# A change to a kernel

A Trainium2 kernel in raw Bass. Each change is traced through the code before it is run; then its result is given, and at the end why.

## The inputs

From the reference program:

~~~python
D_MODEL = 1024
BATCH = 1
SEQ = 256
DEPTH = 2
GRID_W = 64
CTX_LEN = 256
MIX_WIDTH = D_MODEL
N_BRANCH = 3
EPS = 1e-6
ROPE_THETA = 10000.0
SSD_HEAD_DIM = 64
SSD_HEADS = MIX_WIDTH // SSD_HEAD_DIM
SSD_GROUPS = 4
SSD_HPG = SSD_HEADS // SSD_GROUPS
SSD_STATE = 128
SSD_CONV = 5
SSD_CHUNK = 128
SSD_CONV_DIM = MIX_WIDTH + 2 * SSD_GROUPS * SSD_STATE
SSD_PROJ = MIX_WIDTH + SSD_CONV_DIM + 2 * SSD_HEADS
RWKV_HEAD_DIM = 64
RWKV_HEADS = MIX_WIDTH // RWKV_HEAD_DIM
RWKV_DECAY_LORA = 64
RWKV_AAA_LORA = 64
RWKV_GATE_LORA = 128
RWKV_GN_EPS = 64e-5
RWKV_PROJ = 3 * MIX_WIDTH + RWKV_DECAY_LORA + RWKV_AAA_LORA + RWKV_GATE_LORA
RWKV_SPLITS = [MIX_WIDTH, 2 * MIX_WIDTH, 3 * MIX_WIDTH, 3 * MIX_WIDTH + RWKV_DECAY_LORA, 3 * MIX_WIDTH + RWKV_DECAY_LORA + RWKV_AAA_LORA]
NA_HEAD_DIM = 64
NA_HEADS = MIX_WIDTH // NA_HEAD_DIM
NA_ROWS = 8
NA_COLS = 16
NA_QBLK = 16
NA_PROJ = 3 * MIX_WIDTH
GATE_PROJ = N_BRANCH * D_MODEL
MOE_GROUPS = 4
MOE_EXPERTS_PER_GROUP = 4
~~~

The reference program's inputs, by name, type and shape:

~~~text
x: float32 [1, 256, 1024]
c: float32 [1, 1024]
ctx: float32 [1, 256, 1024]
c_ctx: float32 [1024]
w_mod: float32 [2, 1024, 6144]
b_mod: float32 [2, 6144]
norm1_w: float32 [2, 1024]
norm2_w: float32 [2, 1024]
w_in: float32 [2, 1024, 12576]
ssd_conv_w: float32 [2, 5, 2048]
ssd_conv_b: float32 [2, 2048]
ssd_dt_bias: float32 [2, 2, 16]
ssd_a_log: float32 [2, 2, 16]
ssd_d: float32 [2, 16]
ssd_norm_w: float32 [2, 1024]
rwkv_mu: float32 [2, 3328]
rwkv_w0: float32 [2, 2, 1024]
rwkv_w2: float32 [2, 2, 64, 1024]
rwkv_a0: float32 [2, 2, 1024]
rwkv_a2: float32 [2, 2, 64, 1024]
rwkv_g2: float32 [2, 128, 1024]
rwkv_k_k: float32 [2, 1024]
rwkv_k_a: float32 [2, 1024]
rwkv_r_k: float32 [2, 16, 64]
rwkv_ln_w: float32 [2, 1024]
rwkv_ln_b: float32 [2, 1024]
na_rpb: float32 [2, 16, 15, 31]
w_branch: float32 [2, 3, 1024, 1024]
w_out: float32 [2, 1024, 1024]
moe_w_group: float32 [2, 1024, 4]
moe_b_group: float32 [2, 4]
moe_w_expert: float32 [2, 1024, 16]
moe_b_expert: float32 [2, 16]
moe_w_gate: float32 [2, 16, 1024, 768]
moe_w_up: float32 [2, 16, 1024, 768]
moe_w_down: float32 [2, 16, 768, 1024]
final_norm_w: float32 [1024]
~~~

## The kernel

This version passes the check below. Parts that the changes do not touch are left out, as marked.

~~~python
from collections import namedtuple
from contextlib import ExitStack, contextmanager
import numpy as np
import concourse.bass as bass
from concourse import mybir
F32 = mybir.dt.float32
ALU = mybir.AluOpType
ACT = mybir.ActivationFunctionType
AX = mybir.AxisListType
P = 128
D = 1024
KT = D // P
LC = 256
TT = 512
NT = TT // P
# ... lines 16 to 22 left out
HT = HID // P
C_Z, C_XBC, C_DT, C_R, C_WA, C_G, C_Q, C_V, C_GATE = 0, 1024, 3072, 3104, 6176, 6304, 6432, 8480, 9504
# ... lines 25 to 32 left out
        CONSTS[name] = (at, n)
        at += n
    return at
# ... lines 36 to 42 stand in the diff
    for name, n in [("norm1", 8), ("norm2", 8), ("b_mod", 48), ("conv_b", 16), ("conv_w", 80),
                    ("ssd_d", 8), ("ssd_norm", 8), ("mu_wa", 1), ("mu_g", 1)]:
        COLS[name] = (at, n)
# ... lines 46 to 50 left out
def constants():
    c = np.zeros((P, N_CONST), np.float32)
    def put(name, a):
        at, n = CONSTS[name]
        c[:, at:at + n] = a.reshape(P, n)
# ... lines 56 to 76 left out
    before = (j[:, None] < j[None]).astype(np.float32)
    bd = {n: (j[:, None] // n == j[None] // n).astype(np.float32) for n in (16, 32, 64)}
    eye64 = np.eye(64, dtype=np.float32)
    put("gmask", np.tile(np.stack([np.concatenate([s, s + eye64], 1) for s in (before, before.T)], 1), (2, 1, 1)))
    put("amask16", np.tile(np.stack([s * bd[16] for s in (before.T, before)], 1), (2, 1, 1)))
    put("eye64", np.tile(eye64, (2, 1)))
    put("bd16", np.tile(bd[16], (2, 1)))
    put("off32", np.tile(bd[32] - bd[16], (2, 1)))
    put("off64", np.tile(bd[64] - bd[32], (2, 1)))
    put("scan", np.tile((np.arange(TT) % 64 > 0).astype(np.float32), (P, 1)))
    put("ssdmask", np.stack([np.where(s + eye > 0, 0.0, NEG) for s in (up, up.T)], 1))
    col = np.arange(64)
    first = np.clip(col - 8, 0, 48)
    ok = (col[None] >= first[:, None]) & (col[None] < first[:, None] + 16)
# ... lines 91 to 96 stand in the diff
        self.eng, self.sem, self.base, self.per, self.n = eng, sem, turn * per if per else 0, per, before
        self.before = before
    def put(self, ins):
        ins.then_inc(self.sem, 1)
        self.n += 1
    def settle(self):
        self.eng.wait_ge(self.sem, self.base + self.n)
    def do(self, ins):
        self.put(ins)
# ... lines 106 to 110 left out
def phase(nc, names):
    _phase[0] += 1
    with ExitStack() as st:
        sems = namedtuple("Semaphores", names)(*(st.enter_context(nc.semaphore(f"{n}_{_phase[0]}")) for n in names.split()))
        yield sems
        for s in sems:
            nc.sync.sem_clear(s)
        nc.all_engine_barrier()
def const(k, name):
    at, n = CONSTS[name]
    return k.const[:, at:at + n]
def col(k, name, j=0, n=1):
    at, _ = COLS[name]
# ... lines 124 to 127 left out
def slab_parts(k, plan, h):
    kind, w, arg = plan
    wv = w.rearrange("(kt p) c -> p kt c", p=P)
    if kind == "plain":
        return [(k.ring[:, h], wv[:, :, arg + 512 * h:arg + 512 * h + 512])]
    wb = k.d.w_branch[k.layer, arg].rearrange("(kt p) c -> p kt c", p=P)
    at = C_GATE + D * arg + 256 * h
    return [(merge_slab(k, h)[:, 0], wv[:, :, at:at + 256]), (merge_slab(k, h)[:, 1], wb[:, :, 256 * h:256 * h + 256])]
def merge_slab(k, h):
    return k.ring[:, h].rearrange("p kt c -> p (kt c)").rearrange("p (w kt c) -> p w kt c", w=2, kt=KT)
def take_first_slabs(k, sp, loaded, amount):
    plan = k.plans.pop(0)
    if not k.asked:
        for h in range(2):
            for dst, src in slab_parts(k, plan, h):
                sp.dma_start(dst, src).then_inc(k.first[h], 16)
    k.n_first += 16 * len(slab_parts(k, plan, 0))
    k.asked = False
    for h in range(2):
        sp.wait_ge(k.first[h], k.n_first)
        sp.sem_inc(loaded[h], amount)
def ask_next_slabs(k, sp, frees):
    if not k.plans:
        return
    for h in range(2):
        sp.wait_ge(*frees[h])
        for dst, src in slab_parts(k, k.plans[0], h):
            sp.dma_start(dst, src).then_inc(k.first[h], 16)
    k.asked = True
def load_slabs(k, sp, s, w, col0, turns):
    wv = w.rearrange("(kt p) c -> p kt c", p=P)
    loaded, free = (s.loaded0, s.loaded1), (s.slab_free0, s.slab_free1)
    take_first_slabs(k, sp, loaded, 16)
    if turns > 1:
        with sp.Fori(0, turns - 1) as it:
            for h in range(2):
                sp.wait_ge(free[h], it + 1)
                sp.dma_start(k.ring[:, h], wv[:, :, bass.ds(it * 1024 + (col0 + 1024 + 512 * h), 512)]).then_inc(loaded[h], 16)
    ask_next_slabs(k, sp, [(free[h], turns) for h in range(2)])
def multiply_slabs(pe, nc, s, ring, rhs, banks, turns):
    loaded, free = (s.loaded0, s.loaded1), (s.slab_free0, s.slab_free1)
    with pe.Fori(0, turns) as it:
        for h in range(2):
            pe.wait_ge(loaded[h], it * 16 + 16)
            for j in range(4):
                pe.wait_ge(s.bank_free, it * 8 + (4 * h + j + 1))
                for kt in range(KT):
                    mm = nc.tensor.matmul(banks[j % len(banks)], ring[:, h, kt, P * j:P * j + P], rhs[:, kt],
                                          start=kt == 0, stop=kt == KT - 1)
                mm.then_inc(s.tile_done, 1)
            pe.wait_ge(s.tile_done, it * 8 + (4 * h + 4))
# ... lines 179 to 221 stand in the diff
            for c in range(2):
                do.do(nc.vector.tensor_tensor(k.mod[:, :, c], pm[:, :, c], b, ALU.add))
# ... lines 224 to 227 left out
def norm(k, src, dst, t0, mode):
    nc, l = k.nc, k.layer
    n = TT - t0
    with ExitStack() as st:
        s = st.enter_context(phase(nc, "square square_used sum root inv scaled moved"))
# ... lines 233 to 236 left out
        block = st.enter_context(nc.Block())
        if mode == 1:
            @block.sync
            def _(sp):
                k.stream.begin(sp)
        @block.scalar
        def _(act):
            for m in range(KT):
                if m >= 2:
                    act.wait_ge(s.square_used, m - 1)
                nc.scalar.activation(sq[:, m % 2, t0:], src[:, m, t0:], ACT.Square).then_inc(s.square, 1)
# ... lines 248 to 259 left out
        def _(pe):
            for m in range(KT):
                pe.wait_ge(s.square, m + 1)
                nc.tensor.matmul(k.bank[0][:, 0:n], const(k, "ones"), sq[:, m % 2, t0:],
                                 start=m == 0, stop=m == KT - 1).then_inc(s.square_used, 1)
        @block.vector
        def _(v):
# ... lines 267 to 271 left out
            each = 2 - t0 // LC
# ... lines 273 to 280 left out
def project(k, w, col0, tiles, dst, t0=0):
# ... lines 282 to 284 left out
        block = st.enter_context(nc.Block())
# ... lines 286 to 288 left out
        def _(sp):
            load_slabs(k, sp, s, w, col0, turns)
        @block.tensor
        def _(pe):
            multiply_slabs(pe, nc, s, k.ring, k.h[:, :, t0:], banks, turns)
        @block.scalar
        def _(act):
            act.sem_inc(s.bank_free, 4)
            with act.Fori(0, turns) as it:
                for j in range(8):
                    act.wait_ge(s.tile_done, it * 8 + (j + 1))
                    nc.scalar.activation(dst[:, bass.ds(it * 8 + j, 1), t0:], three(banks[j % 4], 1), ACT.Copy)\
                        .then_inc(s.bank_free, 1)
def merge(k, b, src, t0):
# ... lines 303 to 305 left out
    with ExitStack() as st:
        s = st.enter_context(phase(nc, "loaded0 loaded1 slab_free gate_done proj_done gate_free sig_done added"))
        sg = st.enter_context(nc.sbuf_tensor(f"sg{l}{b}", [P, 2, TT], F32))
        block = st.enter_context(nc.Block())
        n = TT - t0
        turns = KT // 4
        slab = lambda h: merge_slab(k, h)
        @block.sync
        def _(sp):
            take_first_slabs(k, sp, (s.loaded0, s.loaded1), 32)
            for it in range(1, turns):
                for h in range(2):
                    sp.wait_ge(s.slab_free, 2 * it + h - 1)
                    loaded, at = (s.loaded0, s.loaded1)[h], 512 * it + 256 * h
                    sp.dma_start(slab(h)[:, 0], wg[:, :, C_GATE + D * b + at:C_GATE + D * b + at + 256]).then_inc(loaded, 16)
                    sp.dma_start(slab(h)[:, 1], wb[:, :, at:at + 256]).then_inc(loaded, 16)
            ask_next_slabs(k, sp, [(s.slab_free, 2 * turns - 1), (s.slab_free, 2 * turns)])
# ... lines 323 to 341 left out
        def _(act):
            act.sem_inc(s.gate_free, 2)
            with act.Fori(0, turns) as it:
                for t in range(4):
                    act.wait_ge(s.gate_done, it * 4 + (t + 1))
                    act.wait_ge(s.gate_free, it * 4 + (t + 1))
                    nc.scalar.activation(sg[:, t % 2, t0:], k.bank[t % 2][:, 0:n], ACT.Sigmoid).then_inc(s.sig_done, 1)
        @block.vector
        def _(v):
            with v.Fori(0, turns) as it:
                for t in range(4):
                    v.wait_ge(s.sig_done, it * 4 + (t + 1))
                    v.wait_ge(s.proj_done, it * 4 + (t + 1))
                    dst = k.acc[:, bass.ds(it * 4 + t, 1), t0:]
# ... lines 356 to 366 left out
        block = st.enter_context(nc.Block())
        banks = [b[:, t0:] for b in k.bank[0:4]]
        @block.sync
        def _(sp):
            load_slabs(k, sp, s, k.d.w_out[l], 0, 1)
        @block.tensor
        def _(pe):
            multiply_slabs(pe, nc, s, k.ring, k.acc[:, :, t0:], banks, 1)
        @block.vector
        def _(v):
            add_gated(nc, v, s, k, banks, 16, t0)
def add_gated(nc, v, s, k, banks, at, t0):
    v.sem_inc(s.bank_free, 4)
    for m in range(KT):
        v.wait_ge(s.tile_done, m + 1)
        for c in range(t0 // LC, 2):
            ins = nc.vector.scalar_tensor_tensor(k.x[:, m, LC * c:LC * c + LC], banks[m % 4][:, LC * c - t0:LC * c - t0 + LC],
                                                 k.mod[:, at + m, c:c + 1], k.x[:, m, LC * c:LC * c + LC], ALU.mult, ALU.add)
        ins.then_inc(s.bank_free, 1)
def conv_project(k, xbc):
    nc, l = k.nc, k.layer
    with ExitStack() as st:
        s = st.enter_context(phase(nc, STREAM + " padded taps conv_done taps_free"))
        raw = st.enter_context(nc.sbuf_tensor(f"raw{l}", [P, 2, 2, LC + 4], F32))
        cv = st.enter_context(nc.sbuf_tensor(f"conv{l}", [P, 2, 2, LC], F32))
        block = st.enter_context(nc.Block())
        banks = k.bank[0:4]
        @block.sync
        def _(sp):
            load_slabs(k, sp, s, k.d.w_in[l], C_XBC, 2)
        @block.tensor
        def _(pe):
            multiply_slabs(pe, nc, s, k.ring, k.h, banks, 2)
# ... lines 400 to 418 left out
        def _(v):
# ... lines 420 to 422 left out
            with v.Fori(0, 2) as it:
                do = Steps(v, s.taps, it, 40, 1)
                for j in range(8):
                    v.wait_ge(s.padded, it * 8 + (j + 1))
                    out = cv[:, j % 2]
                    cols = k.cols[:, l, COLS["conv_w"][0]:COLS["conv_w"][0] + 80].rearrange("p (i c) -> p i c", i=5)
                    for i in range(5):
                        w = cols[:, i, bass.ds(it * 8 + j, 1)]
                        src = raw[:, j % 2, :, i:i + LC]
# ... lines 432 to 443 left out
        block = st.enter_context(nc.Block())
# ... lines 445 to 456 left out
                    mm = nc.tensor.transpose(k.bank[4 + j % 4][:, P * q:P * q + P], xbc[:, f + q, P * tt:P * tt + P], const(k, "ident"))
                mm.then_inc(s.turned, 1)
        @block.vector
        def _(v):
            do = Steps(v, s.vec)
            for j in range(8):
                v.wait_ge(s.swapped, j + 1)
                u = xbc[:, 8 + j, LC:]
                nc.vector.tensor_tensor(t1[:, j % 2], k.bank[j % 2][:, 0:LC], const(k, "sin"), ALU.mult).then_inc(s.moved, 1)
                do.do(nc.vector.tensor_tensor(u, u, const(k, "cos"), ALU.mult))
                do.do(nc.vector.tensor_tensor(u, u, t1[:, j % 2], ALU.add))
        @block.scalar
        def _(act):
            for j in range(16):
                tt, f = j // 4, (j % 4) * 2
                act.wait_ge(s.turned, j + 1)
                nc.scalar.activation(xtok[:, tt, P * f:P * f + 2 * P], k.bank[4 + j % 4][:, 0:2 * P], ACT.Copy).then_inc(s.copied, 1)
# ... lines 474 to 479 left out
def decays(k, rows, bias):
    nc, l = k.nc, k.layer
    with ExitStack() as st:
# ... lines 483 to 486 left out
        block = st.enter_context(nc.Block())
        VEC_COLUMNS = 39
        LOGIT, E, DT, PRE, CUM, NCUM, REST, DA = range(8)
        @block.sync
        def _(sp):
            sp.dma_start(wdt[:], k.d.w_in[l].rearrange("(kt p) c -> p kt c", p=P)[:, :, C_DT:C_DT + 32]).then_inc(s.loaded, 16)
            sp.dma_start(par[:], k.d.dt_par[l]).then_inc(s.loaded, 16)
        @block.tensor
        def _(pe):
# ... lines 496 to 502 left out
            turned = k.bank[2][:, 0:384].rearrange("p (a c) -> p a c", c=16)
            for n, (which, d, t) in enumerate((w, d, t) for w in (NCUM, REST, DT) for d in range(2) for t in range(4)):
                mm = nc.tensor.matmul(turned[:, n], arr[:, which, d, P * t:P * t + P], const(k, "ident")[0:16, 0:16],
                                      start=True, stop=True)
            mm.then_inc(s.turned, 1)
        @block.scalar
        def _(act):
            do = Steps(act, s.act)
            act.wait_ge(s.vec, 2)
            do.do(nc.scalar.activation(arr[:, E], arr[:, LOGIT], ACT.Abs))
            do.do(nc.scalar.activation(arr[:, E], arr[:, E], ACT.Exp, scale=-1.0))
            do.do(nc.scalar.activation(arr[:, E], arr[:, E], ACT.Ln, bias=1.0))
            do.do(nc.scalar.activation(par[:, 2:4], par[:, 2:4], ACT.Exp))
        @block.vector
        def _(v):
# ... lines 518 to 538 left out
            for d in range(2):
                for t in range(4):
                    x = slice(P * t, P * t + P)
                    dst = rows[:, d, x]
# ... lines 543 to 554 left out
            for d in range(2):
                for n, (i, t, mid) in enumerate(ssd_segments(d, 0)):
                    dst = rows[:, d, TT + P * n:TT + P * n + P]
                    src = rows[:, d, P * t:P * t + P]
# ... lines 559 to 567 left out
        block = st.enter_context(nc.Block())
        @block.sync
        def _(sp):
            sp.dma_start(k.d.ssd_rows, rows[:]).then_inc(s.stored, 16)
            sp.wait_ge(s.stored, 16)
def ssd_mix(k, xbc, xtok, bias, y, t0):
# ... lines 574 to 576 left out
    with ExitStack() as st:
# ... lines 578 to 580 left out
        cb = st.enter_context(nc.sbuf_tensor(f"cb{l}", [P, NT, TT], F32))
# ... lines 582 to 584 left out
        block = st.enter_context(nc.Block())
# ... lines 586 to 604 left out
        def _(sp):
            with sp.Fori(0, GROUPS) as g:
                for hh in range(4):
                    sp.wait_ge(s.row_free, g * 4 + (hh + 1))
                    src = k.d.ssd_rows[bass.ds(g * 4 + hh, 1)].rearrange("h d c -> h (d c)").to_broadcast([P, 20 * P])
                    sp.dma_start(rowb[:, hh % 2].rearrange("p d c -> p (d c)"), src).then_inc((s.row0, s.row1)[hh % 2], 16)
        v = nc.vector
        def diagonal(g, hh):
# ... lines 613 to 619 left out
            for d in range(2):
                for i in tiles:
                    mask = const(k, "ssdmask")[:, P * d:P * d + P]
                    ins = v.scalar_tensor_tensor(e[:, d, P * i:P * i + P], rowb[:, buf, d, P * i:P * i + P],
                                                 hb[:, buf, 0, d, i:i + 1], mask, ALU.add, ALU.add)
            ins.then_inc(s.diag, 1)
        def weigh(g, hh):
# ... lines 627 to 629 left out
            for d in range(2):
                for i in tiles:
                    x = slice(P * i, P * i + P)
                    ins = v.scalar_tensor_tensor(e[:, d, x], e[:, d, x], hb[:, buf, 2, d, i:i + 1], cb[:, i, x], ALU.mult, ALU.mult)
                for i, t, q, w in runs(d):
                    x = slice(TT + P * q, TT + P * (q + w))
                    ins = v.scalar_tensor_tensor(e[:, d, x], e[:, d, x], hb[:, buf, 2, d, i:i + 1],
# ... lines 637 to 705 left out
        block = st.enter_context(nc.Block())
        banks = [b[:, t0:] for b in k.bank[0:4]]
        @block.sync
        def _(sp):
            load_slabs(k, sp, s, k.d.w_in[l], C_Z, 1)
        @block.tensor
        def _(pe):
            multiply_slabs(pe, nc, s, k.ring, k.h[:, :, t0:], banks, 1)
        @block.scalar
        def _(act):
            act.sem_inc(s.bank_free, 4)
            for j in range(KT):
                act.wait_ge(s.tile_done, j + 1)
                if j >= 2:
                    act.wait_ge(s.multiplied, j - 1)
                nc.scalar.activation(zs[:, j % 2, t0:], banks[j % 4], ACT.Silu).then_inc(s.silu_done, 1)
                act.wait_ge(s.silu_done, j + 1)
                act.sem_inc(s.bank_free, 1)
        @block.vector
        def _(v):
            for j in range(KT):
                v.wait_ge(s.silu_done, j + 1)
                nc.vector.tensor_tensor(y[:, j, t0:], y[:, j, t0:], zs[:, j % 2, t0:], ALU.mult).then_inc(s.multiplied, 1)
def ssd_branch(k, t0):
    nc, l = k.nc, k.layer
    with ExitStack() as st:
# ... lines 732 to 735 left out
        bias = st.enter_context(nc.sbuf_tensor(f"dtcol{l}", [P, 3, 2, NT, 16], F32))
        with nc.sbuf_tensor(f"rows{l}", [16, 2, 10 * P], F32) as rows:
# ... lines 738 to 747 left out
        block = st.enter_context(nc.Block())
        @block.sync
        def _(sp):
            take_first_slabs(k, sp, (s.loaded0, s.loaded1), 16)
            ask_next_slabs(k, sp, [(s.done, 4), (s.done, 8)])
        @block.tensor
        def _(pe):
            for h in range(2):
                pe.wait_ge((s.loaded0, s.loaded1)[h], 16)
                for t in range(NT):
                    j = 4 * h + t
                    for kt in range(KT):
                        mm = nc.tensor.matmul(k.bank[j][:], k.h[:, kt, P * t:P * t + P], k.ring[:, h, kt], start=kt == 0, stop=kt == KT - 1)
                    mm.then_inc(s.done, 1)
        @block.scalar
        def _(act):
            for j in range(8):
                act.wait_ge(s.done, j + 1)
                nc.scalar.activation(dst[:, j % 4, 512 * (j // 4):512 * (j // 4) + 512], k.bank[j][:], ACT.Copy).then_inc(s.copied, 1)
def attend(k, qk, vtok, y, t0):
# ... lines 768 to 771 left out
    with ExitStack() as st:
        s = st.enter_context(phase(nc, "bias0 bias1 cleared added masked scores scored exped recip turned turned_out weighed ready ysaved yturned"))
        bias = st.enter_context(nc.sbuf_tensor(f"nabias{l}", [P, 2, 4, TT], F32))
        sc = st.enter_context(nc.sbuf_tensor(f"sc{l}", [P, 4, TT], F32))
# ... lines 776 to 778 left out
        block = st.enter_context(nc.Block())
        S = k.bank[0:4]
        T = k.bank[4:6]
# ... lines 782 to 786 left out
        def _(sp):
            sp.wait_ge(s.cleared, 1)
            for f in range(KT):
                if f >= 2:
                    sp.wait_ge(s.scored, 2 * last_unit[f - 2] + 2)
                for h in range(2):
                    for q in range(2):
                        for rr in range(2):
                            r = 2 * q + rr
                            src = k.d.na_bias[l, 2 * f + h, 3 - r:7 - r].rearrange("i c k -> c i k")
                            dst = bias[64 * rr:64 * rr + 64, f % 2, 2 * h + q, LC:].rearrange("p (r c) -> p r c", r=4)
                            sp.dma_start(dst, src).then_inc((s.bias0, s.bias1)[f % 2], 16)
        @block.gpsimd
        def _(pool):
            nc.gpsimd.memset(bias[:], 0.0).then_inc(s.cleared, 1)
            for f in range(KT):
                pool.wait_ge((s.bias0, s.bias1)[f % 2], 128 * (f // 2) + 128)
                mask = const(k, "namask").rearrange("p (o c) -> p o c", o=1).to_broadcast([P, 4, 256])
                dst = bias[:, f % 2, :, LC:]
                nc.gpsimd.tensor_tensor(dst, dst, mask, ALU.add).then_inc(s.added, 1)
                pool.wait_ge(s.added, f + 1)
                nc.gpsimd.tensor_scalar(dst, dst, 8.0, None, ALU.mult).then_inc(s.masked, 1)
# ... lines 809 to 818 left out
            def turn(j):
                _, q = units[j // 2]
                pe.wait_ge(s.exped, j + 1)
                if j >= 2:
                    pe.wait_ge(s.turned_out, j - 1)
                for t in range(keys(q) // P):
                    mm = nc.tensor.transpose(T[j % 2][:, P * t:P * t + P], sc[:, j % 4, P * t:P * t + P], const(k, "ident"))
                mm.then_inc(s.turned, 1)
# ... lines 827 to 841 left out
                    nc.tensor.transpose(Y[u % 2][:, P:2 * P], ysb[:, (u - 1) % 2], const(k, "ident")).then_inc(s.ready, 1)
# ... lines 843 to 934 left out
def rwkv_low(k, low):
    nc, l = k.nc, k.layer
    with ExitStack() as st:
        s = st.enter_context(phase(nc, "loaded proj rawin vec shifted"))
        w = st.enter_context(nc.sbuf_tensor(f"wlow{l}", [P, KT, 2 * P], F32))
        raw = st.enter_context(nc.sbuf_tensor(f"rawlow{l}", [P, 2, 2, LC + 2], F32))
        block = st.enter_context(nc.Block())
        @block.sync
        def _(sp):
            sp.dma_start(w[:], k.d.w_in[l].rearrange("(kt p) c -> p kt c", p=P)[:, :, C_WA:C_WA + 2 * P]).then_inc(s.loaded, 16)
        @block.tensor
        def _(pe):
            pe.wait_ge(s.loaded, 16)
            for j in range(2):
                for kt in range(KT):
                    mm = nc.tensor.matmul(k.bank[j], w[:, kt, P * j:P * j + P], k.h[:, kt], start=kt == 0, stop=kt == KT - 1)
                mm.then_inc(s.proj, 1)
# ... lines 952 to 962 left out
        def _(v):
            do = Steps(v, s.vec)
            do.do(nc.vector.memset(raw[:], 0.0))
            for j in range(2):
                v.wait_ge(s.rawin, j + 1)
                token_shift(nc, do, raw[:, j], three(low[:, j], 2), col(k, ("mu_wa", "mu_g")[j]))
# ... lines 969 to 1001 left out
def rwkv_heads(k, low, y, t0):
    nc, l = k.nc, k.layer
    n = TT - t0
    TURNS = KT
# ... lines 1006 to 1009 left out
    with ExitStack() as st:
# ... lines 1011 to 1029 left out
        block = st.enter_context(nc.Block())
# ... lines 1031 to 1446 left out
        def _(v):
# ... lines 1448 to 1518 left out
            def inverse(b, g, z):
                first, _, _ = COUNTS[g, z]
                for j, (_, _, into, how) in enumerate(STAGES[g]):
# ... lines 1522 to 1524 left out
                    dst, bank = slot(z, into), eight(k.bank[2 + 3 * z + j])
# ... lines 1526 to 1618 left out
            nc.vector.tensor_copy(pall[:, :, 0:N_RCOL], k.rcols[:, l]).then_inc(s.vb, 1)
            ts(pall[:, :, KEEP:KEEP + 3], k.rcols[:, l, :, MU:MU + 3], -1.0, 1.0, ALU.mult, ALU.add).then_inc(s.vb, 1)
            ts(pall[:, :, HALF:HALF + 3], k.rcols[:, l, :, MU:MU + 3], 0.5, None, ALU.mult).then_inc(s.vb, 1)
            ts(pall[:, :, KEEP_A], k.rcols[:, l, :, KA], -1.0, 1.0, ALU.mult, ALU.add).then_inc(s.vb, 1)
# ... lines 1623 to 1636 left out
            with v.Fori(0, LOOPED) as it:
                mix(turn_value(it, 0), turn_value(it, 1), Steps(v, s.vb, it, MIX_STEPS, 8), Steps(v, s.va, it, FEATURE_STEPS, FEATURE_STEPS),
                    bass.ds(it, 1), bass.ds(it + 1, 1))
            mix(turn_value(None, LOOPED), turn_value(None, LOOPED + 1), Steps(v, s.vb, LOOPED, MIX_STEPS, 8),
                Steps(v, s.va, LOOPED, FEATURE_STEPS, FEATURE_STEPS), slice(LOOPED, LOOPED + 1), slice(TURNS - 1, TURNS))
            mix(turn_value(None, LOOPED + 1), None, Steps(v, s.vb, LOOPED + 1, MIX_STEPS, 8), None, slice(TURNS - 1, TURNS), None)
def rwkv_branch(k, t0):
    nc, l = k.nc, k.layer
# ... lines 1645 to 1658 stand in the diff
        sel = st.enter_context(nc.sbuf_tensor(f"rs{l}", [P, nt, 4, 4], F32))
        over = st.enter_context(nc.sbuf_tensor(f"ro{l}", [P, nt, 16], F32))
        last = st.enter_context(nc.sbuf_tensor(f"rl{l}", [P, 4], F32))
        row = st.enter_context(nc.sbuf_tensor(f"rr{l}", [16, TT], F32))
        block = st.enter_context(nc.Block())
        OHG, TMP, LS, OH1, OH2, LS2 = range(6)
# ... lines 1665 to 1678 stand in the diff
                                          start=kt == 0, stop=kt == KT - 1)
            mm.then_inc(s.logits, 1)
            pe.wait_ge(s.turned, 1)
            for n in range(nt):
                for m in range(n + 1):
                    before = const(k, "up") if m == n else const(k, "ones")
                    mm = nc.tensor.matmul(k.bank[2][:, 16 * n:16 * n + 16], before, over[:, m], start=m == 0, stop=m == n)
            mm.then_inc(s.ranked, 1)
            pe.wait_ge(s.last, 1)
            for n, t in enumerate(tiles):
                mm = nc.tensor.transpose(k.bank[1][0:16, P * n:P * n + P], over[:, n], const(k, "ident"))
            mm = nc.tensor.transpose(k.bank[3][0:1, 0:P], last[:, 0:1], const(k, "ident"))
            mm.then_inc(s.logits, 1)
        @block.scalar
        def _(act):
            act.wait_ge(s.vec, 3)
            nc.scalar.activation(a[:, TMP], a[:, TMP], ACT.Exp).then_inc(s.act, 1)
            act.wait_ge(s.vec, 19)
            nc.scalar.activation(one[:, EX], one[:, EX], ACT.Exp).then_inc(s.act, 1)
        @block.vector
        def _(v):
# ... lines 1700 to 1706 stand in the diff
            do.do(nc.vector.tensor_reduce(one[:, MX], grp, AX.X, ALU.max))
            do.do(tt(a[:, TMP], grp, one[:, MX].to_broadcast(B4), ALU.subtract))
            v.wait_ge(s.act, 1)
            do.do(nc.vector.tensor_reduce(one[:, SM], a[:, TMP], AX.X, ALU.add))
            do.do(nc.vector.reciprocal(one[:, PT], one[:, SM]))
            pref = const(k, "pref").rearrange("p (o c) -> p o c", o=1).to_broadcast(B4)
            def first_max(dst, src, mx):
                do.do(tt(dst, src, mx.to_broadcast(B4), ALU.is_equal))
                do.do(tt(dst, dst, pref, ALU.mult))
                do.do(nc.vector.tensor_reduce(one[:, PM], dst, AX.X, ALU.max))
# ... lines 1717 to 1741 left out
            ts(over[:], comb, 0.0, None, ALU.is_gt).then_inc(s.turned, 1)
# ... lines 1743 to 1749 left out
            tt(over[:], over[:], comb, ALU.mult).then_inc(s.last, 1)
            v.wait_ge(s.logits, 2)
# ... lines 1752 to 1754 left out
            nc.vector.tensor_copy(row[:, t0:], k.bank[1][0:16, 0:P * nt]).then_inc(s.turned, 1)
def turn_tokens(k, dst, t0):
    nc = k.nc
    with ExitStack() as st:
        s = st.enter_context(phase(nc, "turned copied"))
        block = st.enter_context(nc.Block())
        jobs = [(n, half) for n in range((TT - t0) // P) for half in range(2)]
        @block.tensor
        def _(pe):
            for j, (n, half) in enumerate(jobs):
                if j >= 4:
                    pe.wait_ge(s.copied, j - 3)
                for f in range(4):
                    mm = nc.tensor.transpose(k.bank[j % 4][:, P * f:P * f + P], k.h[:, 4 * half + f, t0 + P * n:t0 + P * n + P], const(k, "ident"))
                mm.then_inc(s.turned, 1)
        @block.scalar
        def _(act):
            for j, (n, half) in enumerate(jobs):
                act.wait_ge(s.turned, j + 1)
                nc.scalar.activation(dst[:, n, 512 * half:512 * half + 512], k.bank[j % 4], ACT.Copy).then_inc(s.copied, 1)
class WeightStream:
    def __init__(self, k, st, e):
        nc, l = k.nc, k.layer
        self.E, self.rounds = e, EXPERTS // e
# ... lines 1779 to 1787 stand in the diff
        self.gate = k.d.moe_w_gate[l].rearrange("e (kt p) c -> p e kt c", p=P)
        self.up = k.d.moe_w_up[l].rearrange("e (kt p) c -> p e kt c", p=P)
        self.dn = k.d.moe_w_down[l].rearrange("e (f p) c -> p e f c", p=P)
    def ask_gu(self, sp, g):
        r, kt, j = g // KT, g % KT, g % self.n_gu
        for w, src in enumerate((self.gate, self.up)):
            sp.dma_start(self.gu[:, j, :, w], src[:, self.E * r:self.E * r + self.E, kt]).then_inc(self.gu_in[j], 16)
    def ask_down(self, sp, d):
# ... lines 1796 to 1801 stand in the diff
        for d in range(self.n_down):
            self.ask_down(sp, d)
        for g in range(KT, self.n_gu):
            self.ask_gu(sp, g)
    def rest(self, sp):
        for r in range(self.rounds):
            for kt in range(KT):
                g = KT * r + kt
                if g >= self.n_gu:
                    sp.wait_ge(self.gu_free, self.E * (g - self.n_gu + 1))
                    self.ask_gu(sp, g)
            for f in range(HT):
                d = HT * r + f
                if d >= self.n_down:
                    sp.wait_ge(self.down_free, self.E * (d - self.n_down + 1))
                    self.ask_down(sp, d)
def experts(k, rt, tok, ws, t0):
    nc, l = k.nc, k.layer
    n, nt = TT - t0, (TT - t0) // P
    E, R = ws.E, ws.rounds
    C = P // E
    with ExitStack() as st:
# ... lines 1824 to 1828 left out
        block = st.enter_context(nc.Block())
        wide, outs = k.bank[2:5], k.bank[5:7]
        rows = [slice(C * i, C * i + C) for i in range(E)]
        @block.sync
        def _(sp):
            ws.rest(sp)
        @block.vector
        def _(v):
            def onehots(r):
                for t in range(nt):
                    for i in range(E):
                        iota, pos = const(k, "iota")[:, 0:C], rt.pos[:, t, E * r + i:E * r + i + 1]
                        w = rt.w[:, t, E * r + i:E * r + i + 1]
                        nc.vector.tensor_scalar(oh[:, t, rows[i]], iota, pos, None, ALU.is_equal)
                        ins = nc.vector.tensor_scalar(ohw[:, t, rows[i]], iota, pos, w, ALU.is_equal, ALU.mult)
                ins.then_inc(s.onehot, 1)
            def add_scattered(r):
                for m in range(KT):
                    v.wait_ge(s.sc_done, r * KT + m + 1)
# ... lines 1848 to 1862 stand in the diff
            ac = nc.scalar.activation
            def take_tokens(r, half):
                act.wait_ge(s.gathered, 2 * r + half + 1)
                ac(xs[:, 4 * half:4 * half + 4].rearrange("p a c -> p (a c)"), k.bank[half], ACT.Copy).then_inc(s.gath_in, 1)
            def take_scatter(r):
                act.wait_ge(s.sturned, r + 1)
                ac(oht[:, r % 2], k.bank[7][:, 0:n], ACT.Copy).then_inc(s.s_in, 1)
# ... lines 1870 to 1872 left out
            for r in range(R):
                act.wait_ge(ws.gu_free, E * KT * (r + 1))
                ac(hrow[:, 0:512], wide[0], ACT.Silu)
                ac(hrow[:, 512:768], wide[1][:, 0:256], ACT.Silu).then_inc(s.silu, 1)
# ... lines 1877 to 1880 left out
                ac(hid[:, 4:6].rearrange("p a c -> p (a c)"), wide[1][:, 0:256], ACT.Copy).then_inc(s.hid_in, 1)
# ... lines 1882 to 1884 left out
                for half in range(2):
                    if half:
                        act.wait_ge(ws.down_free, E * HT * (r + 1))
                    else:
                        act.wait_ge(s.out_done, E * (r + 1))
                    ac(ys[:, 512 * half:512 * half + 512], outs[half], ACT.Copy).then_inc(s.ys_in, 1)
        @block.tensor
        def _(pe):
            mm, turn, ident = nc.tensor.matmul, nc.tensor.transpose, const(k, "ident")
# ... lines 1894 to 1907 left out
            def gate_and_up(r, kt):
                g = KT * r + kt
                pe.wait_ge(ws.gu_in[g % ws.n_gu], 32 * (g // ws.n_gu + 1))
                for i in range(3):
                    for e in range(E):
                        cols = ws.gu[:, g % ws.n_gu, e].rearrange("p w c -> p (w c)")
# ... lines 1914 to 1956 left out
def experts_dense(k, flag, t0):
    nc, l = k.nc, k.layer
    n = TT - t0
    R = 3
    with ExitStack() as st:
        s = st.enter_context(phase(nc, "gu0 gu1 gu2 down w0 gu_free down_free w_free gate_done up_done gu_bank_free silu_done hidden_done hidden_free hmul out_done out_bank_free"))
        gu = st.enter_context(nc.sbuf_tensor(f"dense_gu{l}", [P, R, 2, KT, P], F32))
        down = st.enter_context(nc.sbuf_tensor(f"dense_down{l}", [P, HT, D], F32))
# ... lines 1965 to 1967 left out
        block = st.enter_context(nc.Block())
# ... lines 1969 to 2015 left out
        def _(act):
            left_over = act.value_load(flag[0:1, 0:1], min_val=0, max_val=1)
            with act.If(left_over > 0):
                with act.Fori(0, EXPERTS) as e:
                    for f in range(HT):
                        act.wait_ge(s.gate_done, e * HT + (f + 1))
                        act.wait_ge(s.gu_bank_free, e * HT + (f + 1))
                        nc.scalar.activation(sg[:, f % 2, t0:], k.bank[f % 2][:, 0:n], ACT.Silu).then_inc(s.silu_done, 1)
# ... lines 2024 to 2048 left out
        block = st.enter_context(nc.Block())
        @block.vector
        def _(v):
            for m in range(KT):
                for c in range(t0 // LC, 2):
                    x = k.x[:, m, LC * c:LC * c + LC]
                    nc.vector.scalar_tensor_tensor(x, k.acc[:, m, LC * c:LC * c + LC], k.mod[:, 40 + m, c:c + 1], x, ALU.mult, ALU.add).then_inc(s.added, 1)
            v.wait_ge(s.added, KT * (2 - t0 // LC))
# ... lines 2057 to 2060 left out
        block = st.enter_context(nc.Block())
        @block.vector
        def _(v):
            for buf, value in bufs:
                nc.vector.memset(buf, value).then_inc(s.cleared, 1)
            v.wait_ge(s.cleared, len(bufs))
class State:
    pass
def program(nc, d):
    with ExitStack() as st:
# ... lines 2071 to 2074 left out
        k.first = [st.enter_context(nc.semaphore(f"first_slab{h}")) for h in range(2)]
        k.n_first, k.asked = 0, False
        k.bank = [st.enter_context(nc.psum_tensor(f"bank{i}", [P, 512], F32))[:] for i in range(8)]
        k.x, k.h, k.acc, k.br = (sb(n, [P, KT, TT]) for n in ("x", "h", "acc", "branch"))
        k.const, k.cols, k.rcols = sb("consts", [P, N_CONST]), sb("cols", [P, DEPTH, N_COL]), sb("rcols", [P, DEPTH, 8, N_RCOL])
# ... lines 2080 to 2099 stand in the diff
                ssd_branch(k, t0)
                natten_branch(k, t0)
            rwkv_branch(k, t0)
            with nc.sbuf_tensor(f"ringb{l}", [P, 2, KT, 512], F32) as ring:
                k.ring = ring
                k.plans = [("merge", d.w_in[l], 1), ("plain", d.w_out[l], 0)]
                merge(k, 1, k.br, t0)
                residual_out(k, t0)
            with ExitStack() as es:
                each = 1 + t0 // LC
                k.stream = WeightStream(k, es, each)
                norm(k, k.x, k.h, t0, 1)
                rt = State()
# ... lines 2113 to 2119 stand in the diff
                for sem in k.stream.sems:
                    nc.sync.sem_clear(sem)
                nc.all_engine_barrier()
            experts_dense(k, flag, t0)
            residual_ffn(k, t0)
        k.normcol = lambda m: k.final[:, m:m + 1]
        norm(k, k.x, k.h, LC, "cols")
        with phase(nc, "stored") as s, nc.Block() as block:
            @block.sync
            def _(sp):
                sp.dma_start(d.out.rearrange("(kt p) t -> p kt t", p=P), k.h[:, :, LC:]).then_inc(s.stored, 16)
                sp.wait_ge(s.stored, 16)
# ... lines 2132 to 2139 left out
    a["cvec"] = np.stack([tiles(i["c_ctx"]), tiles(i["c"][0])], -1)
    a["final"] = tiles(i["final_norm_w"])
# ... lines 2142 to 2160 left out
def kernel(**inputs):
# ... lines 2162 to 2166 left out
    d["ssd_rows"] = nc.dram_tensor("ssd_rows", [16, 2, 10 * P], F32).ap()
# ... lines 2168 to 2172 left out
~~~

## The check

Each version is built for the chip and then run in the instruction-level simulator with its race detector on. The run must end, and the outputs must be finite and agree with the reference within bounds. A version can fail by a data race, a semaphore race, a deadlock, NaN or inf, wrong values, a read of memory that it has not written, or a refusal by the build. The simulator fills memory that was never written with NaN and refuses most reads of bytes that still belong to an earlier tile. The race detector takes semaphore waits and drains, with what follows from them, as order. Queue order serves between TensorE's matmuls and transposes, except in the row-tile case below; on another engine it does not order a compute instruction's write after an earlier compute instruction's read, whatever the distance. It also counts as data races, when nothing orders them, two engines on one PSUM bank and 32-partition quadrant, reads included; two matmuls from different row tiles of one tiling mode into one bank and quadrant; and two Pool instructions in which different Q7 cores both read or both write the same 16 partitions, the cores being counted from each operand's start partition. A wait on an engine's compute instruction covers its earlier compute instructions. Most reads of SBUF or PSUM bytes last written under another tensor's name are refused, padding included.

## Change 1, to the kernel above

~~~diff
--- before.py
+++ after.py
@@ -36,7 +36,7 @@
 N_CONST = _layout([("ident", P), ("ones", P), ("headones", P), ("rope_perm", P), ("cos", 256),
                    ("sin", 256), ("up", P), ("gmask", 2 * P), ("amask16", 2 * 64), ("eye64", 64),
                    ("bd16", 64), ("off32", 64), ("off64", 64), ("scan", TT), ("ssdmask", 2 * P),
-                   ("namask", 256), ("pref", 4), ("iota", P)])
+                   ("namask", 256), ("pref", 4), ("iota", P), ("modsel", 2)])
 COLS = {}
 def _columns():
     at = 0
@@ -91,6 +91,7 @@
     put("namask", np.tile(np.where(ok, 0.0, NEG), (2, 4)))
     put("pref", np.tile(np.arange(4, 0, -1, dtype=np.float32), (P, 1)))
     put("iota", np.tile(i.astype(np.float32), (P, 1)))
+    put("modsel", (i[:, None] % 32 == np.arange(2)[None]).astype(np.float32))
     return c
 class Steps:
     def __init__(self, eng, sem, turn=0, per=0, before=0):
@@ -179,43 +180,79 @@
             pe.sem_inc(free[h], 1)
 def modulation(k):
     nc, l = k.nc, k.layer
-    with ExitStack() as st:
-        s = st.enter_context(phase(nc, "loaded0 loaded1 slab_free0 slab_free1 rows_done row_free turned silu_c vec"))
-        sc = st.enter_context(nc.sbuf_tensor(f"silu_c{l}", [P, KT, 2], F32))
-        rows = st.enter_context(nc.sbuf_tensor(f"mod_rows{l}", [2, 12, 512], F32))
+    NR = 5
+    with ExitStack() as st:
+        s = st.enter_context(phase(nc, " ".join(f"slab{i}" for i in range(NR)) + " slab_free rows_done rows_in turned rows_free padded silu_c small rest vec"))
+        sc = st.enter_context(nc.sbuf_tensor(f"silu_c{l}", [P, KT, 32], F32))
+        rows = st.enter_context(nc.sbuf_tensor(f"mod_rows{l}", [P, 2, 512], F32))
+        ring = st.enter_context(nc.sbuf_tensor(f"mod_ring{l}", [P, NR, 4, 1024], F32))
         block = st.enter_context(nc.Block())
         pm = three(k.bank[0][:, 0:96], 48)
-        TURNS = 6
+        slabs = [s.slab0, s.slab1, s.slab2, s.slab3, s.slab4]
+        wv = k.d.w_mod[l].rearrange("(kt p) c -> p kt c", p=P)
+        small = [(k.cvec[:], k.d.cvec), (k.const[:], k.d.consts), (k.cols[:], k.d.cols)] if l == 0 else []
+        rest = [(k.x[:], k.d.xT.rearrange("(kt p) t -> p kt t", p=P)), (k.rcols[:], k.d.rcols), (k.final[:], k.d.final)] if l == 0 else []
         @block.sync
         def _(sp):
-            load_slabs(k, sp, s, k.d.w_mod[l], 0, TURNS)
+            for dst, src in small:
+                sp.dma_start(dst, src).then_inc(s.small, 16)
+            for n in range(12):
+                if n >= NR:
+                    sp.wait_ge(s.slab_free, 8 * (n - NR + 1))
+                cb, hf = n // 2, n % 2
+                sp.dma_start(ring[:, n % NR], wv[:, 4 * hf:4 * hf + 4, 1024 * cb:1024 * cb + 1024]).then_inc(slabs[n % NR], 16)
+            for dst, src in rest:
+                sp.dma_start(dst, src).then_inc(s.rest, 16)
+            plan = k.plans[0]
+            for h in range(2):
+                for dst, src in slab_parts(k, plan, h):
+                    sp.dma_start(dst, src).then_inc(k.first[h], 16)
+            k.asked = True
+            if rest:
+                sp.wait_ge(s.rest, 16 * len(rest))
         @block.scalar
         def _(act):
-            nc.scalar.activation(sc[:], k.cvec[:], ACT.Silu).then_inc(s.silu_c, 1)
-            act.sem_inc(s.row_free, 2)
-            with act.Fori(0, TURNS) as it:
-                for h in range(2):
-                    act.wait_ge(s.rows_done, it * 2 + (h + 1))
-                    nc.scalar.activation(rows[:, bass.ds(it * 2 + h, 1)], k.bank[1 + h][0:2].rearrange("p (o c) -> p o c", o=1), ACT.Copy)\
-                        .then_inc(s.row_free, 1)
+            act.wait_ge(s.padded, 1)
+            if small:
+                act.wait_ge(s.small, 16 * len(small))
+            nc.scalar.activation(sc[:, :, 0:2], k.cvec[:], ACT.Silu).then_inc(s.silu_c, 1)
+            for j in range(12):
+                act.wait_ge(s.rows_done, 4 * (j + 1))
+                if j >= 2:
+                    act.wait_ge(s.rows_free, j - 1)
+                nc.scalar.activation(rows[:, j % 2], k.bank[1 + j % 4], ACT.Copy).then_inc(s.rows_in, 1)
         @block.tensor
         def _(pe):
+            def turn(j):
+                pe.wait_ge(s.rows_in, j + 1)
+                for q in range(4):
+                    mm = nc.tensor.matmul(pm[:, 4 * j + q], rows[:, j % 2, P * q:P * q + P], const(k, "modsel"), start=True, stop=True)
+                mm.then_inc(s.rows_free, 1)
             pe.wait_ge(s.silu_c, 1)
-            with pe.Fori(0, TURNS) as it:
-                for h in range(2):
-                    pe.wait_ge((s.loaded0, s.loaded1)[h], it * 16 + 16)
-                    pe.wait_ge(s.row_free, it * 2 + (h + 1))
-                    for kt in range(KT):
-                        mm = nc.tensor.matmul(k.bank[1 + h][0:2], sc[:, kt], k.ring[:, h, kt], start=kt == 0, stop=kt == KT - 1)
-                    mm.then_inc(s.rows_done, 1)
-                    pe.wait_ge(s.rows_done, it * 2 + (h + 1))
-                    pe.sem_inc((s.slab_free0, s.slab_free1)[h], 1)
-            pe.wait_ge(s.row_free, 2 + 2 * TURNS)
-            for j in range(48):
-                mm = nc.tensor.transpose(pm[:, j], rows[:, j // 4, P * (j % 4):P * (j % 4) + P], const(k, "ident")[0:2, 0:2])
-            mm.then_inc(s.turned, 1)
+            for n in range(12):
+                cb, hf = n // 2, n % 2
+                pe.wait_ge(slabs[n % NR], 16 * (n // NR + 1))
+                for i in range(2):
+                    j = 2 * cb + i
+                    if hf == 0 and j >= 4:
+                        pe.wait_ge(s.rows_in, j - 3)
+                    for g in range(4):
+                        mm = nc.tensor.matmul(k.bank[1 + j % 4][32 * g:32 * g + 32], sc[:, 4 * hf + g], ring[:, n % NR, g, 512 * i:512 * i + 512],
+                                              start=hf == 0, stop=hf == 1)
+                        if hf:
+                            mm.then_inc(s.rows_done, 1)
+                        else:
+                            mm.then_inc(s.slab_free, 1)
+                if hf == 0 and cb:
+                    turn(2 * cb - 2)
+                    turn(2 * cb - 1)
+            turn(10)
+            turn(11)
+            pe.wait_ge(s.rows_free, 12)
+            pe.sem_inc(s.turned, 1)
         @block.vector
         def _(v):
+            nc.vector.memset(sc[:], 0.0).then_inc(s.padded, 1)
             do = Steps(v, s.vec)
             v.wait_ge(s.turned, 1)
             b = col(k, "b_mod", 0, 48)
@@ -1645,14 +1682,13 @@
     with nc.sbuf_tensor(f"low{l}", [P, 2, TT], F32) as low:
         rwkv_low(k, low)
         rwkv_heads(k, low, k.br, t0)
-def route(k, rt, slots, t0):
+def route(k, rt, ws, slots, t0):
     nc, l = k.nc, k.layer
     tiles = list(range(t0 // P, NT))
     nt = len(tiles)
     with ExitStack() as st:
-        s = st.enter_context(phase(nc, "loaded logits vec act turned ranked last stored"))
-        wr = st.enter_context(nc.sbuf_tensor(f"wr{l}", [P, KT, 20], F32))
-        br = st.enter_context(nc.sbuf_tensor(f"rb{l}", [P, 20], F32))
+        s = st.enter_context(phase(nc, "logits vec act turned ranked last stored"))
+        wr, br = ws.wr, ws.br
         lg = st.enter_context(nc.sbuf_tensor(f"lg{l}", [P, nt, 20], F32))
         a = st.enter_context(nc.sbuf_tensor(f"ra{l}", [P, 8, nt, 4], F32))
         one = st.enter_context(nc.sbuf_tensor(f"r1{l}", [P, 8, nt, 1], F32))
@@ -1665,14 +1701,12 @@
         MX, EX, SM, PT, MX2, W1, W2, PM = range(8)
         @block.sync
         def _(sp):
-            sp.dma_start(wr[:], k.d.router_w[l].rearrange("(kt p) c -> p kt c", p=P)).then_inc(s.loaded, 16)
-            sp.dma_start(br[:], k.d.router_b[l:l + 1].to_broadcast([P, 20])).then_inc(s.loaded, 16)
             sp.wait_ge(s.turned, 2)
             sp.dma_start(k.d.comb[:, t0:], row[:, t0:]).then_inc(s.stored, 16)
             sp.wait_ge(s.stored, 16)
         @block.tensor
         def _(pe):
-            pe.wait_ge(s.loaded, 32)
+            pe.wait_ge(ws.router_in, 32)
             for n, t in enumerate(tiles):
                 for kt in range(KT):
                     mm = nc.tensor.matmul(k.bank[0][:, 20 * n:20 * n + 20], k.h[:, kt, P * t:P * t + P], wr[:, kt],
@@ -1700,7 +1734,7 @@
             do = Steps(v, s.vec)
             tt, B4 = nc.vector.tensor_tensor, [P, nt, 4]
             v.wait_ge(s.logits, 1)
-            v.wait_ge(s.loaded, 32)
+            v.wait_ge(ws.router_in, 32)
             do.do(tt(lg[:], k.bank[0][:, 0:20 * nt].rearrange("p (t c) -> p t c", c=20),
                      br[:].rearrange("p (o c) -> p o c", o=1).to_broadcast([P, nt, 20]), ALU.add))
             grp = lg[:, :, 0:4]
@@ -1779,9 +1813,12 @@
         self.n_gu, self.n_down = 10 // e, HT
         self.gu = st.enter_context(nc.sbuf_tensor(f"gu{l}", [P, self.n_gu, e, 2, HID], F32))
         self.down = st.enter_context(nc.sbuf_tensor(f"down{l}", [P, self.n_down, e, D], F32))
-        names = "gu_free down_free " + " ".join(f"gu{i}" for i in range(self.n_gu)) + " " + " ".join(f"down{i}" for i in range(self.n_down))
+        self.wr = st.enter_context(nc.sbuf_tensor(f"wr{l}", [P, KT, 20], F32))
+        self.br = st.enter_context(nc.sbuf_tensor(f"rb{l}", [P, 20], F32))
+        self.router = [(self.wr[:], k.d.router_w[l].rearrange("(kt p) c -> p kt c", p=P)), (self.br[:], k.d.router_b[l:l + 1].to_broadcast([P, 20]))]
+        names = "gu_free down_free router_in " + " ".join(f"gu{i}" for i in range(self.n_gu)) + " " + " ".join(f"down{i}" for i in range(self.n_down))
         sems = {n: st.enter_context(nc.semaphore(f"{n}_stream{l}")) for n in names.split()}
-        self.gu_free, self.down_free = sems["gu_free"], sems["down_free"]
+        self.gu_free, self.down_free, self.router_in = sems["gu_free"], sems["down_free"], sems["router_in"]
         self.gu_in = [sems[f"gu{i}"] for i in range(self.n_gu)]
         self.down_in = [sems[f"down{i}"] for i in range(self.n_down)]
         self.sems = list(sems.values())
@@ -1796,6 +1833,8 @@
         r, f, j = d // HT, d % HT, d % self.n_down
         sp.dma_start(self.down[:, j], self.dn[:, self.E * r:self.E * r + self.E, f]).then_inc(self.down_in[j], 16)
     def begin(self, sp):
+        for dst, src in self.router:
+            sp.dma_start(dst, src).then_inc(self.router_in, 16)
         for g in range(KT):
             if g < self.n_gu:
                 self.ask_gu(sp, g)
@@ -1848,15 +1887,15 @@
                     nc.vector.tensor_tensor(k.acc[:, m, t0:], k.acc[:, m, t0:], k.bank[m % 2][:, 0:n], ALU.add).then_inc(s.acc_in, 1)
             onehots(0)
             for r in range(R):
+                if r + 1 < R:
+                    v.wait_ge(s.gathered, 2 * r + 2)
+                    v.wait_ge(s.sturned, r + 1)
+                    onehots(r + 1)
                 if r:
                     add_scattered(r - 1)
                 v.wait_ge(s.silu, r + 1)
                 nc.vector.tensor_tensor(hrow[:, 0:256], hrow[:, 0:256], wide[1][:, 256:512], ALU.mult)
                 nc.vector.tensor_tensor(hrow[:, 256:768], hrow[:, 256:768], wide[2], ALU.mult).then_inc(s.hid, 1)
-                if r + 1 < R:
-                    v.wait_ge(s.gathered, 2 * r + 2)
-                    v.wait_ge(s.sturned, r + 1)
-                    onehots(r + 1)
             add_scattered(R - 1)
         @block.scalar
         def _(act):
@@ -2080,20 +2119,13 @@
         k.cvec, k.final = sb("cvec", [P, KT, 2]), sb("final", [P, KT])
         flag = st.enter_context(nc.sbuf_tensor("left_over", [1, 1], mybir.dt.int32))
         k.mod, k.nscale = sb("mod", [P, 48, 2]), sb("nscale", [P, 2, KT, 2])
-        with phase(nc, "loaded") as s, nc.Block() as block:
-            @block.sync
-            def _(sp):
-                for dst, src in ((k.x[:], d.xT.rearrange("(kt p) t -> p kt t", p=P)), (k.const[:], d.consts), (k.cols[:], d.cols),
-                                 (k.rcols[:], d.rcols), (k.cvec[:], d.cvec), (k.final[:], d.final)):
-                    sp.dma_start(dst, src).then_inc(s.loaded, 16)
-                sp.wait_ge(s.loaded, 6 * 16)
         for l in range(DEPTH):
             k.layer = l
             t0 = LC if l == DEPTH - 1 else 0
             with nc.sbuf_tensor(f"ring{l}", [P, 2, KT, 512], F32) as ring:
                 k.ring = ring
                 w = d.w_in[l]
-                k.plans = [("plain", d.w_mod[l], 0), ("plain", w, C_XBC), ("plain", w, C_Z), ("merge", w, 0), ("plain", w, C_Q),
+                k.plans = [("plain", w, C_XBC), ("plain", w, C_Z), ("merge", w, 0), ("plain", w, C_Q),
                            ("plain", w, C_V), ("merge", w, 2)]
                 modulation(k)
                 norm(k, k.x, k.h, 0, 0)
@@ -2113,7 +2145,7 @@
                 with nc.sbuf_tensor(f"pos{l}", [P, NT, 18], F32) as pos, nc.sbuf_tensor(f"rw{l}", [P, NT, 18], F32) as rw:
                     rt.pos, rt.w, rt.flag = pos, rw, flag
                     clear(k, (k.acc[:], 0.0), (pos[:], -1.0), (rw[:], 0.0))
-                    route(k, rt, P // each, t0)
+                    route(k, rt, k.stream, P // each, t0)
                     tok = k.br[:].rearrange("p (t a) c -> p t (a c)", t=NT)
                     turn_tokens(k, tok, t0)
                     experts(k, rt, tok, k.stream, t0)
~~~

### Trace

1. Hunks in order.
 - `_layout`: adds constant `modsel`, 2 columns; `put("modsel", ...)` sets a 1 where partition % 32 equals the column.
 - `modulation`: rewritten. New `sc` [P, 8, 32], `rows` [P, 2, 512], `mod_ring` [P, 5, 4, 1024]; semaphores `slab0..4`, `slab_free`, `rows_done`, `rows_in`, `rows_free`, `padded`, `small`, `rest`; banks 0 to 4. Initial loads move in here.
 - `route`: takes `ws`; `wr`, `br` and `router_in` come from the stream.
 - `WeightStream`: owns `wr`, `br`, `router_in`; `begin` issues both loads first.
 - `experts`: `onehots(r + 1)` moves ahead of `add_scattered(r - 1)` and the `hrow` products.
 - `program`: the loading phase goes; `k.plans` no longer starts with `w_mod`; `route` gets `k.stream`.

2. `modsel` values. The stationary operand `sc[:, 4 * hf + g]` is [128, 32], of which columns 0 and 1 are real and 30 are zero. Output partitions 32g and 32g+1 hold the two conditions for kt = g and kt = 4+g. Then `rows.T @ modsel` sums partitions 0, 32, 64, 96 into column 0 and 1, 33, 65, 97 into column 1. All eight kt slices enter once, and `pm[:, 4 * j + q]` is [128, 2]. The arithmetic is right.

3. Is every byte of `sc` written before PE reads it? VectorE runs `memset(sc[:], 0.0).then_inc(s.padded, 1)`, ACT waits `padded` 1, then writes `sc[:, :, 0:2]` and increments `silu_c`, for which PE waits. ACT also waits `small` 16 * 3 = 48 at l = 0, the full count of three DMAs, so `cvec` and `const` have landed. PE's read of `modsel` follows `rows_in`, which follows that wait. VectorE reads `b_mod` only after `turned`. Ordered, and initialised.

4. Are the column-tiled matmuls legal? Outputs start at partitions 0, 32, 64, 96, contraction is 128 rows, N is 512 fp32, which is one bank. All use the same row tile, so the row-tile rule is not touched. As the Trainium skill's PSUM page states, `first_mm` clears the bank over the quadrants written, so the four groups of one bank, in different quadrants, do not clear each other. The hf = 0 write has `start`, and the hf = 1 write adds to it. Between the two only bank 0 is written by `turn`. Sound.

5. Bank reuse between PE and ACT. For cb = 0, j = 0, 1 use banks 1, 2; cb = 1, banks 3, 4; cb = 2, j = 4 returns to bank 1 after `pe.wait_ge(s.rows_in, 1)`. ACT reads bank 1 for j = 0 after `rows_done` 4, and the four increments come from the four hf = 1 matmuls of j = 0. ACT's copy into `rows[:, j % 2]` waits `rows_free` j-1, which `turn(j - 2)` supplies. No bank is shared at one time.

6. Can PE and ACT block each other? At cb = 1, n = 2, `turn(0)` needs `rows_in` 1, which needs `rows_done` 4, supplied at n = 1. `turn(1)` needs `rows_in` 2, supplied likewise. At cb = 2, j = 5 waits `rows_in` 2, already reached; `turn(2)` then needs copy 2, which needs `rows_free` 1 from `turn(0)`. The chain moves.

7. The slab ring: what counts `slab_free`? SP waits `8 * (n - NR + 1)` for n >= 5, which assumes 8 increments for every slab. PE's increments stand in a branch: `if hf: mm.then_inc(s.rows_done, 1)`, `else: mm.then_inc(s.slab_free, 1)`. A slab has 2 values of i times 4 of g, so 8 matmuls, but only slabs with hf = 0, the even n, raise `slab_free`. Odd n raise `rows_done` alone. No `sem_inc` on `slab_free` appears elsewhere in the phase, whose four other engine bodies are printed.

8. Run by hand. `slab_free` after consumption of n = 0: 8; n = 1: 8; n = 2: 16; n = 3: 16; n = 4: 24; n = 6: 32; n = 8: 40; n = 10: 48.
 - n = 5 asks for 8: met after slab 0.
 - n = 6 asks for 16: met after slab 2, later than needed but safe for slot 1.
 - n = 7 asks for 24: met after slab 4.
 - n = 8 asks for 32: met after slab 6, which was issued already.
 - n = 9 asks for 40: met after slab 8, issued already.
 - n = 10 asks for 8 * 6 = 48.

 Before slab 10 the even slabs 0, 2, 4, 6, 8 give 40. The last 8 come only from the matmuls of n = 10, which wait `slabs[0] >= 16 * (10 // 5 + 1)` = 48. That semaphore stands at 32 from n = 0 and n = 5. So SP waits for PE, and PE waits for the DMA that SP has not issued. n = 11 would ask for 56, above the total of 48 for the whole phase.

9. Is there an escape? The waits of SP are in program order in one stream, so the DMA for n = 10 cannot be issued past its wait. PE takes `wait_ge(slabs[0], 48)` at n = 10 in its own stream. ACT has j = 0..9 at most, then waits `rows_done` 44. VectorE waits `turned` 1, which is never raised. Nothing else supplies the missing counts. The block never ends on any schedule.

10. Does something fail earlier? Slot overwrites: n = 5 replaces slot 0 after slab 0's eight reads; every later wait is on a count reached after the replaced slab's reads, since PE's matmuls complete in order. No race there. A slab semaphore per slot with 16 per load is right for n up to 9: n = 9 waits `slab4` 32. Space: `mod_ring` is 80 KiB, `rows` 4 KiB, `sc` 1 KiB, the ring 32 KiB, four state tensors 64 KiB, and `consts` 2950 * 4 = 11800 bytes, about 193 KiB with a few KiB of small tensors, against about 208 KiB. It fits.

11. Remaining hunks. `route` waits `ws.router_in` 32 for two loads issued in `begin`, and the semaphore sits in `self.sems`, so it is cleared with the rest. In `experts`, the moved `onehots(r + 1)` keeps its waits on `gathered` and `sturned`; PE's order of scatter against turn is left out, so that place stays open. `rest` loads of `x` are awaited before the phase ends, though SP never reaches them.

12. Weighing. Step 8 is certain in the first layer's `modulation`, the first phase of the program, on every schedule. The only open place is far later. The forecast is a hang: SP stuck at `slab_free` 48 with 40 present, PE stuck at `slab0` 48 with 32 present.

Verdict before the run: it deadlocks (chance of passing: 3 in 100).

### Result

The version deadlocked.

~~~text
DeadlockException: Deadlock detected!
simulate(): machine quiescent with 11 timeline(s) still parked — deadlock:
  Core 0: PE waits for SP, SP waits for PE.
  The program has branches, so an instruction said to be still to come may never run.
  Core 0: PE is stuck at I-259 (EventSemaphore, just before kernel.py:240): slab0_1 (Sem102) is 32 and must be >= 48. SP I-71 (DMACopy, kernel.py:203) would add 16, but SP is stuck at it.
  Core 0: SP is stuck at I-71 (DMACopy, kernel.py:203): slab_free_1 (Sem107) is 40 and must be >= 48. PE I-260 (Matmult, kernel.py:240) would add 1, but comes 1 instruction after I-259, where PE is stuck; 7 more instructions would add to it.
  Core 0: DVE is stuck at I-304 (TensorTensor, kernel.py:260): turned_1 (Sem110) is 0 and must be >= 1. PE I-299 (EventSemaphore, just after kernel.py:229) would add 1, but comes 33 instructions after I-259, where PE is stuck.
  Core 0: PL is stuck at I-329 (EventSemaphore): barrier_Pool_Activation_PE_DVE_SP_gather (Sem96) is 0 and must be >= 4. SP I-326 
~~~

## Trying a fix

Steps 7 and 8 found it: SP at `slab_free` 40 of 48 and PE at `slab0` 32 of 48. Odd slabs raise only `rows_done`, also eight times each. SP must count the replaced slab on the semaphore its own matmuls raise. This keeps one increment per matmul and needs no new PE stall.

~~~diff
--- before.py
+++ after.py
@@ -199,5 +199,6 @@
             for n in range(12):
                 if n >= NR:
-                    sp.wait_ge(s.slab_free, 8 * (n - NR + 1))
+                    old = n - NR
+                    sp.wait_ge((s.slab_free, s.rows_done)[old % 2], 8 * (old // 2 + 1))
                 cb, hf = n // 2, n % 2
                 sp.dma_start(ring[:, n % NR], wv[:, 4 * hf:4 * hf + 4, 1024 * cb:1024 * cb + 1024]).then_inc(slabs[n % NR], 16)
~~~

For n = 5 to 11 SP asks for `slab_free` 8, `rows_done` 8, 16, 16, 24, 24 and `slab_free` 32, each reached when slab n - 5 has been read, so both the cycle and early overwriting are excluded. No space or semaphore is added. The remaining risk is a second fault that the hang hid, chiefly the moved `onehots(r + 1)` in `experts`, whose counterpart order on PE is left out. A pass is likelier than not. Chance of passing: 77 in 100.

The patched version passed the check.

The pass confirms that SP and PE now finish `modulation`, and it exposed no fault in the moved `onehots(r + 1)`, which no run tested alone; the patched version was not run on a chip. The patch cures the fault, since each wait is now reached when the replaced slab has been read; it still protects its slot, and the patch gives up nothing. PE could instead raise a count for every slab. The forecast's list runs together: n = 7 and n = 9 ask `slab_free` for 16 and 24, not `rows_done`.

## Why change 1 failed

The rule comes from the code: a wait needs increments that can arrive before it. Before the change, `load_slabs` waited per half for `it + 1`, and PE ran `pe.sem_inc((s.slab_free0, s.slab_free1)[h], 1)` after every slab, outside any branch.

A chip would be harmed too: the code's wait cannot be met, and the Trainium skill's page on debugging hangs names an unsatisfiable set of semaphore waits as a cause of a hang (not run).

The trace in hindsight. The forecast was right. Step 8 decided it, with step 7's finding that only even slabs raise `slab_free`.

Step 7 is false in "whose four other engine bodies are printed": besides SP there are three, and VectorE's has lines left out after its wait for `turned`.

Step 11 left the moved `onehots` open on left-out lines. The patched version keeps that move and passes, so the doubt is settled for the check; on a chip it is not run.

To carry over. For every refill of a ring, total the increments of the semaphore it waits on, slab by slab, and compare the wait with what can arrive before that refill. Look hardest at the last refills, and at a branch that decides which semaphore a slab's reads raise.
